# Scalar engine's schedule over the first three weight pairs of the normed projection stage (rough products, normalised splits, shared drain of the PSUM banks)

A Trainium2 kernel in raw Bass, reviewed for correctness before it was run.

## The reference

~~~python
import math
import jax, jax.numpy as jnp
from jax import lax
import numpy as np
D_MODEL = 1024
BATCH = 1
SEQ = 512
DEPTH = 1
GDN_HEADS = 4
GDN_HEAD_DIM = 128
GDN_WIDTH = GDN_HEADS * GDN_HEAD_DIM
CONV_WIDTH = 4
GDN_CHUNK = 64
DSA_HEADS = 4
DSA_HEAD_DIM = 128
DSA_WIDTH = DSA_HEADS * DSA_HEAD_DIM
Q_RANK = 256
KV_RANK = 256
IDX_HEADS = 16
IDX_DIM = 64
IDX_TOPK_MAX = 256
Q_BLOCK = 128
REL_BUCKETS = 32
REL_MAX_DIST = 1024
PEER_HEADS = 8
PEER_KEYS = 128
PEER_EXPERTS = PEER_KEYS * PEER_KEYS
PEER_KEY_DIM = 256
PEER_TOPK = 16
PEER_BLOCK = 128
MIX_WIDTH = GDN_WIDTH + DSA_WIDTH
IN_SPLIT_SIZES = (GDN_WIDTH, GDN_WIDTH, GDN_WIDTH, GDN_WIDTH, GDN_HEADS, GDN_HEADS,
                  Q_RANK, KV_RANK, IDX_DIM, IDX_HEADS)
IN_WIDTH = sum(IN_SPLIT_SIZES)
EPS = 1e-6
F32 = jnp.float32
kernel_name = "hybrid_gdn_dsa_peer_block"
def rms_norm(x, g):
    xf = x.astype(F32)
    y = xf * lax.rsqrt(jnp.mean(xf * xf, axis=-1, keepdims=True) + EPS)
    return (y * g.astype(F32)).astype(x.dtype)
def layer_norm(x, g, b):
    xf = x.astype(F32)
    mu = jnp.mean(xf, axis=-1, keepdims=True)
    xc = xf - mu
    y = xc * lax.rsqrt(jnp.mean(xc * xc, axis=-1, keepdims=True) + EPS)
    return (y * g.astype(F32) + b.astype(F32)).astype(x.dtype)
def l2_normalize(x):
    xf = x.astype(F32)
    return xf * lax.rsqrt(jnp.sum(xf * xf, axis=-1, keepdims=True) + EPS)
def causal_depthwise_conv(x, w):
    c = x.shape[-1]
    return lax.conv_general_dilated(
        x, w[:, None, :].astype(x.dtype), window_strides=(1,),
        padding=((CONV_WIDTH - 1, 0),), dimension_numbers=('NWC', 'WIO', 'NWC'),
        feature_group_count=c)
def gated_delta_rule(q, k, v, g, beta):
    bsz, t_len, h, dk = q.shape
    dv = v.shape[-1]
    c = GDN_CHUNK
    n = t_len // c
    q = q.astype(F32) * (dk ** -0.5)
    def chunk4(a):
        return a.astype(F32).reshape(bsz, n, c, h, a.shape[-1]).transpose(0, 3, 1, 2, 4)
    def chunk3(a):
        return a.astype(F32).reshape(bsz, n, c, h).transpose(0, 3, 1, 2)
    q, k, v = chunk4(q), chunk4(k), chunk4(v)
    g = jnp.cumsum(chunk3(g), axis=-1)
    beta = chunk3(beta)
    tril = jnp.tril(jnp.ones((c, c), dtype=bool))
    strict = jnp.tril(jnp.ones((c, c), dtype=bool), -1)
    decay = jnp.exp(jnp.where(tril, g[..., :, None] - g[..., None, :], -jnp.inf))
    k_beta = k * beta[..., None]
    v_beta = v * beta[..., None]
    a_mat = jnp.where(strict, jnp.einsum('bhncd,bhnsd->bhncs', k_beta, k) * decay, 0.0)
    eye = jnp.eye(c, dtype=F32)
    t_inv = lax.linalg.triangular_solve(a_mat + eye, jnp.broadcast_to(eye, a_mat.shape),
                                        left_side=True, lower=True, unit_diagonal=True)
    u = jnp.einsum('bhncs,bhnse->bhnce', t_inv, v_beta)
    w = jnp.einsum('bhncs,bhnsd->bhncd', t_inv, k_beta * jnp.exp(g)[..., None])
    attn = jnp.einsum('bhncd,bhnsd->bhncs', q, k) * decay
    def step(state, xs):
        q_c, k_c, u_c, w_c, g_c, a_c = xs
        v_new = u_c - jnp.einsum('bhcd,bhde->bhce', w_c, state)
        o_c = (jnp.einsum('bhcd,bhde->bhce', q_c * jnp.exp(g_c)[..., None], state)
               + jnp.einsum('bhcs,bhse->bhce', a_c, v_new))
        g_last = g_c[..., -1:]
        state = (state * jnp.exp(g_last)[..., None]
                 + jnp.einsum('bhcd,bhce->bhde', k_c * jnp.exp(g_last - g_c)[..., None], v_new))
        return state, o_c
    xs = (q.transpose(2, 0, 1, 3, 4), k.transpose(2, 0, 1, 3, 4), u.transpose(2, 0, 1, 3, 4),
          w.transpose(2, 0, 1, 3, 4), g.transpose(2, 0, 1, 3), attn.transpose(2, 0, 1, 3, 4))
    s0 = jnp.zeros((bsz, h, dk, dv), F32)
    _, o = lax.scan(step, s0, xs)
    return o.transpose(1, 0, 3, 2, 4).reshape(bsz, t_len, h, dv)
def gdn_mixer(q, k, v, z, a, b, conv_w, a_log, dt_bias, norm_g):
    bsz, t_len, _ = q.shape
    qkv = jax.nn.silu(causal_depthwise_conv(jnp.concatenate([q, k, v], axis=-1), conv_w))
    q, k, v = jnp.split(qkv, [GDN_WIDTH, 2 * GDN_WIDTH], axis=-1)
    q = l2_normalize(q.reshape(bsz, t_len, GDN_HEADS, GDN_HEAD_DIM))
    k = l2_normalize(k.reshape(bsz, t_len, GDN_HEADS, GDN_HEAD_DIM))
    v = v.reshape(bsz, t_len, GDN_HEADS, GDN_HEAD_DIM)
    g = -jnp.exp(a_log.astype(F32)) * jax.nn.softplus(a.astype(F32) + dt_bias.astype(F32))
    beta = jax.nn.sigmoid(b.astype(F32))
    o = gated_delta_rule(q, k, v, g, beta)
    o = rms_norm(o, norm_g) * jax.nn.silu(z.reshape(bsz, t_len, GDN_HEADS, GDN_HEAD_DIM).astype(F32))
    return o.reshape(bsz, t_len, GDN_WIDTH).astype(z.dtype)
def rel_bucket(dist):
    max_exact = REL_BUCKETS // 2
    n = jnp.maximum(dist, 0)
    nf = jnp.maximum(n, 1).astype(F32)
    large = max_exact + (jnp.log(nf / max_exact) / math.log(REL_MAX_DIST / max_exact)
                         * (REL_BUCKETS - max_exact)).astype(jnp.int32)
    large = jnp.minimum(large, REL_BUCKETS - 1)
    return jnp.where(n < max_exact, n, large)
def dsa_mixer(c_q, c_kv, k_idx, w_idx, q_norm_g, kv_norm_g, w_q_up, w_qidx_up, w_kv_up,
              idx_ln_g, idx_ln_b, rel_bias):
    bsz, t_len, _ = c_q.shape
    cq = rms_norm(c_q, q_norm_g)
    q = (cq @ w_q_up).reshape(bsz, t_len, DSA_HEADS, DSA_HEAD_DIM)
    q_idx = (cq @ w_qidx_up).reshape(bsz, t_len, IDX_HEADS, IDX_DIM)
    ckv = rms_norm(c_kv, kv_norm_g)
    kv = (ckv @ w_kv_up).reshape(bsz, t_len, DSA_HEADS, 2 * DSA_HEAD_DIM)
    k, v = kv[..., :DSA_HEAD_DIM], kv[..., DSA_HEAD_DIM:]
    k_idx = layer_norm(k_idx, idx_ln_g, idx_ln_b).astype(F32)
    w_idx = w_idx.astype(F32) * (IDX_HEADS ** -0.5 * IDX_DIM ** -0.5)
    topk = min(IDX_TOPK_MAX, t_len // 4)
    nb = t_len // Q_BLOCK
    scale = DSA_HEAD_DIM ** -0.5
    key_pos = jnp.arange(t_len)
    def blk(a):
        return a.reshape(bsz, nb, Q_BLOCK, *a.shape[2:]).swapaxes(0, 1)
    def attend_block(args):
        i, q_b, qi_b, wi_b = args
        t_pos = i * Q_BLOCK + jnp.arange(Q_BLOCK)
        causal = key_pos[None, :] <= t_pos[:, None]
        idx_logits = jnp.einsum('bthd,bsd->bths', qi_b.astype(F32), k_idx)
        score = jnp.einsum('bths,bth->bts', jax.nn.relu(idx_logits), wi_b)
        score = jnp.where(causal[None], score, -jnp.inf)
        _, sel = lax.top_k(score, topk)
        k_sel = jax.vmap(lambda kk, ii: kk[ii])(k, sel)
        v_sel = jax.vmap(lambda vv, ii: vv[ii])(v, sel)
        logits = jnp.einsum('bthd,btkhd->bhtk', q_b.astype(F32), k_sel.astype(F32)) * scale
        dist = t_pos[None, :, None] - sel
        bias = rel_bias[rel_bucket(dist)].astype(F32)
        logits = logits + bias.transpose(0, 3, 1, 2)
        logits = jnp.where((dist >= 0)[:, None], logits, -jnp.inf)
        p = jax.nn.softmax(logits, axis=-1)
        out = jnp.einsum('bhtk,btkhd->bthd', p, v_sel.astype(F32))
        return out.astype(q_b.dtype)
    outs = lax.map(attend_block, (jnp.arange(nb), blk(q), blk(q_idx), blk(w_idx)))
    return outs.swapaxes(0, 1).reshape(bsz, t_len, DSA_WIDTH)
def peer_ffn(h, w_query, sub_keys_1, sub_keys_2, expert_u, expert_v):
    bsz, t_len, d = h.shape
    nb = t_len // PEER_BLOCK
    n_tok = bsz * PEER_BLOCK
    half = PEER_KEY_DIM // 2
    hb = h.reshape(bsz, nb, PEER_BLOCK, d).swapaxes(0, 1).reshape(nb, n_tok, d)
    def block(xb):
        qy = (xb @ w_query).reshape(n_tok, PEER_HEADS, 2, half)
        s1 = jnp.einsum('nhd,hkd->nhk', qy[:, :, 0], sub_keys_1).astype(F32)
        s2 = jnp.einsum('nhd,hkd->nhk', qy[:, :, 1], sub_keys_2).astype(F32)
        v1, i1 = lax.top_k(s1, PEER_TOPK)
        v2, i2 = lax.top_k(s2, PEER_TOPK)
        cand = (v1[..., :, None] + v2[..., None, :]).reshape(n_tok, PEER_HEADS, PEER_TOPK * PEER_TOPK)
        cidx = (i1[..., :, None] * PEER_KEYS + i2[..., None, :]).reshape(n_tok, PEER_HEADS, PEER_TOPK * PEER_TOPK)
        top_s, pos = lax.top_k(cand, PEER_TOPK)
        eidx = jnp.take_along_axis(cidx, pos, axis=-1)
        gates = jax.nn.softmax(top_s, axis=-1)
        u = expert_u[eidx]
        vv = expert_v[eidx]
        act = jax.nn.gelu(jnp.einsum('nhkd,nd->nhk', u, xb).astype(F32), approximate=False)
        return jnp.einsum('nhk,nhkd->nd', (gates * act).astype(vv.dtype), vv)
    y = lax.map(block, hb)
    return y.reshape(nb, bsz, PEER_BLOCK, d).swapaxes(0, 1).reshape(bsz, t_len, d)
def setup_inputs(seed: int = 0) -> dict:
    key = jax.random.key(seed)
    ks = jax.random.split(key, 24)
    nrm = lambda k, shape, s: jax.random.normal(k, shape, F32) * s
    gain = lambda k, shape: 1.0 + 0.02 * jax.random.normal(k, shape, F32)
    dt = jnp.exp(jax.random.uniform(ks[4], (DEPTH, GDN_HEADS), F32, math.log(1e-3), math.log(1e-1)))
    return {
        "x": nrm(ks[0], (BATCH, SEQ, D_MODEL), 1.0),
        "ln1_g": gain(ks[1], (DEPTH, D_MODEL)),
        "w_in": nrm(ks[2], (DEPTH, D_MODEL, IN_WIDTH), D_MODEL ** -0.5),
        "conv_w": nrm(ks[3], (DEPTH, CONV_WIDTH, 3 * GDN_WIDTH), CONV_WIDTH ** -0.5),
        "a_log": jnp.log(jax.random.uniform(ks[5], (DEPTH, GDN_HEADS), F32, 1.0, 16.0)),
        "dt_bias": dt + jnp.log(-jnp.expm1(-dt)),
        "gdn_norm_g": gain(ks[6], (DEPTH, GDN_HEAD_DIM)),
        "q_norm_g": gain(ks[7], (DEPTH, Q_RANK)),
        "kv_norm_g": gain(ks[8], (DEPTH, KV_RANK)),
        "w_q_up": nrm(ks[9], (DEPTH, Q_RANK, DSA_WIDTH), Q_RANK ** -0.5),
        "w_qidx_up": nrm(ks[10], (DEPTH, Q_RANK, IDX_HEADS * IDX_DIM), Q_RANK ** -0.5),
        "w_kv_up": nrm(ks[11], (DEPTH, KV_RANK, 2 * DSA_WIDTH), KV_RANK ** -0.5),
        "idx_ln_g": gain(ks[12], (DEPTH, IDX_DIM)),
        "idx_ln_b": nrm(ks[13], (DEPTH, IDX_DIM), 0.02),
        "w_out": nrm(ks[14], (DEPTH, MIX_WIDTH, D_MODEL), MIX_WIDTH ** -0.5),
        "ln2_g": gain(ks[15], (DEPTH, D_MODEL)),
        "peer_w_query": nrm(ks[16], (DEPTH, D_MODEL, PEER_HEADS * PEER_KEY_DIM), D_MODEL ** -0.5),
        "peer_sub_keys_1": nrm(ks[17], (DEPTH, PEER_HEADS, PEER_KEYS, PEER_KEY_DIM // 2), (PEER_KEY_DIM // 2) ** -0.5),
        "peer_sub_keys_2": nrm(ks[18], (DEPTH, PEER_HEADS, PEER_KEYS, PEER_KEY_DIM // 2), (PEER_KEY_DIM // 2) ** -0.5),
        "peer_u": nrm(ks[19], (DEPTH, PEER_EXPERTS, D_MODEL), D_MODEL ** -0.5),
        "peer_v": nrm(ks[20], (DEPTH, PEER_EXPERTS, D_MODEL), PEER_HEADS ** -0.5),
        "rel_bias": nrm(ks[21], (REL_BUCKETS, DSA_HEADS), 0.5),
        "final_g": gain(ks[22], (D_MODEL,)),
    }
def reference(x, ln1_g, w_in, conv_w, a_log, dt_bias, gdn_norm_g, q_norm_g, kv_norm_g,
              w_q_up, w_qidx_up, w_kv_up, idx_ln_g, idx_ln_b, w_out, ln2_g, peer_w_query,
              peer_sub_keys_1, peer_sub_keys_2, peer_u, peer_v, rel_bias, final_g):
    offsets = [int(o) for o in np.cumsum(IN_SPLIT_SIZES)[:-1]]
    for l in range(DEPTH):
        h = rms_norm(x, ln1_g[l])
        proj = h @ w_in[l]
        gq, gk, gv, gz, ga, gb, cq, ckv, kidx, widx = jnp.split(proj, offsets, axis=-1)
        o_a = gdn_mixer(gq, gk, gv, gz, ga, gb, conv_w[l], a_log[l], dt_bias[l], gdn_norm_g[l])
        o_b = dsa_mixer(cq, ckv, kidx, widx, q_norm_g[l], kv_norm_g[l], w_q_up[l], w_qidx_up[l],
                        w_kv_up[l], idx_ln_g[l], idx_ln_b[l], rel_bias)
        x = x + jnp.concatenate([o_a, o_b], axis=-1) @ w_out[l]
        x = x + peer_ffn(rms_norm(x, ln2_g[l]), peer_w_query[l], peer_sub_keys_1[l],
                         peer_sub_keys_2[l], peer_u[l], peer_v[l])
    return rms_norm(x, final_g)
_drawn_inputs = setup_inputs
def setup_inputs(seed=0):
    import zlib
    import numpy as np
    out = dict(_drawn_inputs(seed))
    spreads = {}
    factors = {'gdn_norm_g': 21.178,
     'q_norm_g': 3.041,
     'kv_norm_g': 5.239,
     'idx_ln_g': 3.426,
     'idx_ln_b': 3.719,
     'final_g': 7.969,
     'ln2_g': 7.972}
    for name, (base, spread) in spreads.items():
        noise = np.random.default_rng([zlib.crc32(name.encode()), seed]).standard_normal(out[name].shape)
        drawn = base * np.exp(spread * noise) if base else spread * noise
        out[name] = __import__('jax').numpy.asarray(drawn.astype(out[name].dtype))
    for name, factor in factors.items():
        out[name] = (out[name] * factor).astype(out[name].dtype)
    return out
~~~

## The kernel before

This version deadlocked:

~~~text
DeadlockException: Deadlock detected!
simulate(): machine quiescent with 51 timeline(s) still parked — deadlock:
  core 0 I-1276: parked on DeviceAcquire { device: Engine { engine: Pool, component: WAIT_STAGE }, role: OTHER, parts: DeviceParts { mask: 65535, mode: 0 } }
  core 0 I-127: parked on SemWait { wait: SyncWait { sync_type: semaphore, id: 123, ant_name: Some("in_normed"), wait_mode: sem_ge_imm, wait_value: Some(7), wait_reg: None }, receive_overhead_ns: 8 }
  core 0 I-129: parked on DeviceAcquire { device: Engine { engine: Activation, component: WAIT_STAGE }, role: OTHER, parts: DeviceParts { mask: 65535, mode: 0 } }
  core 0 I-131: parked on DeviceAcquire { device: Engine { engine: Activation, component: WAIT_STAGE }, role: OTHER, parts: DeviceParts { mask: 65535, mode: 0 } }
  core 0 I-15413: parked on SemWait { wait: SyncWait { sync_type: semaphore, id: 111, ant_name: Some("in_w_low"), wait_mode: sem_ge_reg, wait_value: None, wait_reg: Some("SP_tmp_83") }, receive_overhead_ns: 0 }
  core 0 I-417: parked on SemWait { wait: SyncWait { sync_type: semaphore, id: 110, ant_name: Some("in_w_high"), wait_mode: sem_ge_imm, wait_value: Some(3), wait_reg: None }, receive_overhead_ns: 7 }
  core 0 I-419: parked on DeviceAcquire { device: Engine { engine: DVE, component: WAIT_STAGE }, role: OTHER, parts: DeviceParts { mask: 65535, mode: 0 } }
[cut]
~~~

Parts that the change does not touch are left out, as marked.

~~~python
from contextlib import ExitStack
import math
import numpy as np
import concourse.bass as bass
from concourse import mybir
F32 = mybir.dt.float32
F32R = mybir.dt.float32r
U32 = mybir.dt.uint32
BF16 = mybir.dt.bfloat16
ACT = mybir.ActivationFunctionType
ALU = mybir.AluOpType
AX = mybir.AxisListType
P = 128
T = 512
NB = T // P
D = 1024
DC = D // P
H = 4
CONV = 4
CHUNK = 64
NCH = T // CHUNK
RANK = 256
IH, IDIM = 16, 64
TOPK = 128
BUCKETS = 32
PH, PK, PTOP = 8, 128, 16
CH = 32
EPS = 1e-6
PAD = CONV - 1
OWN = NB - 1
EARLY_DOTS = 104
DENSE = NB - 1
TD = DENSE * P
QKV_T = 3 * H
Z0, CQ0, CKV0, KI0, AB0 = 12, 16, 18, 20, 21
NPROJ = 22
NEG = -1e30
TAKEN = -3.0e38
OUT_OF_REACH = -2.0e38
C_ID, C_ONES, C_CUM, C_SAME, C_HALF0, C_ANTI, C_IOTA, C_CHUNKS = 0, 1, 2, 3, 4, 6, 7, 8
LEVELS = 6
K_ID, K_FAR, K_NEAR, K_CUM, K_M0, K_MT = 0, 1, 2, 3, 4, 5
C_N = C_CHUNKS + (K_MT + LEVELS + 1) // 2
FAR = 1e30
V_LN1, V_LN2, V_FIN, V_CONV, V_GDN, V_QN, V_KVN, V_IG, V_IB, V_EPS, V_ALOG, V_DTB, V_QK, V_ROWS, V_N = (
    0, 8, 16, 24, 72, 73, 75, 77, 78, 79, 80, 84, 88, 96, 96 + 2 * 16)
CAND_ROWS = ((0, 1, 16), (1, 2, 8), (2, 4, 5), (4, 8, 3), (8, 16, 1))
STARTS_OF = tuple(sum((b - a) * w for a, b, w in CAND_ROWS[:k]) for k in range(len(CAND_ROWS)))
CANDS = sum((b - a) * w for a, b, w in CAND_ROWS)
def constants():
    r, c = np.arange(P)[:, None], np.arange(P)[None, :]
    same = r // CHUNK == c // CHUNK
    t = np.zeros((P, C_N, P), np.float32)
    t[:, C_ID] = r == c
    t[:, C_ONES] = 1
    t[:, C_CUM] = same & (r <= c)
    t[:, C_SAME] = same
    t[:, C_HALF0] = (r < CHUNK) & (c >= 0)
    t[:, C_HALF0 + 1] = (r >= CHUNK) & (c >= 0)
    t[:, C_ANTI] = r + c == P - 1
    t[:, C_IOTA] = c + 0 * r
    chunk = t[:, C_CHUNKS:].reshape(P, -1, CHUNK)
    r, c = r % CHUNK, c[:, :CHUNK]
    chunk[:, K_ID] = r == c
    chunk[:, K_FAR] = FAR * (c >= r)
    chunk[:, K_NEAR] = -FAR * (c < r)
    chunk[:, K_CUM] = r <= c
    for level in range(LEVELS):
        w = 1 << level
        low = lambda r, c: (r // (2 * w) == c // (2 * w)) & (r // w % 2 == 1) & (c // w % 2 == 0)
        if level == 0:
            chunk[:, K_M0] = low(r, c)
        chunk[:, K_MT + level] = low(c, r)
    t[:, C_CHUNKS:] = chunk.reshape(P, -1, P)
    return t.reshape(P, C_N * P)
def bucket_rows():
    dist = T - 1 - np.arange(T + P)
    n = np.maximum(dist, 0)
    exact = BUCKETS // 2
    nf = np.maximum(n, 1).astype(np.float32)
    large = exact + (np.log(nf / np.float32(exact)) / np.float32(math.log(1024 / exact))
                     * np.float32(BUCKETS - exact)).astype(np.int32)
    b = np.where(n < exact, n, np.minimum(large, BUCKETS - 1))
    return (b[None, :] == np.arange(BUCKETS)[:, None]).astype(np.float32)
def row_tables():
    starts = np.array([at + k * w for at, (a, b, w) in zip(STARTS_OF, CAND_ROWS) for k in range(b - a)])
    steps = np.diff(starts, prepend=0)
    order = np.concatenate([np.arange(0, PTOP, 2), np.arange(1, PTOP, 2)])
    return np.concatenate([starts[order], steps[order]]).astype(np.float32)
class Tables:
    def __init__(self, nc, outer):
        self.nc = nc
        self.held = []
        self.bank = [outer.enter_context(nc.psum_tensor(f"bank{i}", [P, T], F32)) for i in range(6)]
        self.pair = outer.enter_context(nc.psum_tensor("bank67", [P, 2 * T], F32))
        self.bank += [self.pair[:, k * T:(k + 1) * T] for k in range(2)]
        self.cst = outer.enter_context(nc.sbuf_tensor("cst", [P, C_N * P], F32))
        self.vec = outer.enter_context(nc.sbuf_tensor("vec", [P, V_N], F32))
    def sem(self, name):
        self.held.append(self.nc.alloc_semaphore(name=name))
        return self.held[-1]
    def free_semaphores(self):
        self.nc.clear_and_free_semaphores(self.held)
        self.nc.all_engine_barrier()
        self.held = []
    def c(self, k, n=1):
        return self.cst[:, k * P:(k + n) * P]
    def chunk(self, k, n=1):
        return self.cst[:, C_CHUNKS * P + k * CHUNK:C_CHUNKS * P + (k + n) * CHUNK]
    def per_block(self, k):
        return self.chunk(k).unsqueeze(1).to_broadcast([P, NB, CHUNK])
def blocks(ap):
    return ap.rearrange("p (b c) -> p b c", b=NB)
def pairs(eng, cuts, body, lead=0):
    for k, (a, b) in enumerate(zip(cuts, cuts[1:])):
        for u in range(a, min(b, lead)):
            body(u, k)
        a = max(a, lead)
        if b - a == 1:
            body(a, k)
        elif b > a:
            with eng.Fori(a, b) as u:
                body(u, k)
def normed_stage(t, tag, w_d, n, source, gain, hi, lo, rough, dest, y, square, side=None, fetch=None, then=None):
    nc = t.nc
    LEAD = 3
    loaded = [t.sem(f"{tag}_loaded{s}") for s in range(2)]
    (w_high, w_low, summed, stored, high, low, rough_high, rough_low, squared, squared_odd, added, rooted, inverted,
     normed) = (t.sem(f"{tag}_{k}") for k in (
         "w_high", "w_low", "summed", "stored", "high", "low", "rough_high", "rough_low", "squared", "squared_odd",
         "added", "rooted", "inverted", "normed"))
    side = side(stored) if side else {}
    if fetch:
        arrived = [t.sem(f"{tag}_arrived{c}") for c in range(DC // 2)]
        ones_in, gains_in, rest_in = (t.sem(f"{tag}_{k}") for k in ("ones_in", "gains_in", "rest_in"))
        norm_cols = slice(0, (C_ONES + 1) * P)
    plain = ((0, 1, n // 2), lambda u, s, k: None)
    def early(u):
        return isinstance(u, int) and u < LEAD
    def bank(u, s):
        return t.bank[4 + s if isinstance(u, int) and u == 1 else s]
    with ExitStack() as ctx:
        raw = ctx.enter_context(nc.sbuf_tensor(f"{tag}_raw", [P, 2, D], F32))
        whi = ctx.enter_context(nc.sbuf_tensor(f"{tag}_whi", [P, 2, D], F32R))
        wlo = ctx.enter_context(nc.sbuf_tensor(f"{tag}_wlo", [P, 2, D], F32R))
        inv = ctx.enter_context(nc.sbuf_tensor(f"{tag}_inv", [P, T], F32))[:]
        if y is None:
            slots = [side["spare"][:, k, :] for k in range(2)]
        else:
            slots = [y[:, c, :] for c in range(DC)]
        weight = lambda c: t.vec[:, gain + c:gain + c + 1]
        with nc.Block() as block:
            @block.sync
            def _(sp):
                def load(u, k):
                    for s in range(2):
                        if not (isinstance(u, int) and u == 0):
                            sp.wait_ge(w_low, 2 * u + s - 1)
                        sp.dma_start(raw[:, s, :], w_d[2 * u + s]).then_inc(loaded[s], 16)
                if fetch:
                    x_d, cst_d, vec_d = fetch
                    sp.dma_start(t.vec[:], vec_d).then_inc(gains_in, 16)
                    sp.dma_start(source[:, 0:2, :], x_d[:, 0:2, :]).then_inc(arrived[0], 16)
                    sp.dma_start(raw[:, 0, :], w_d[0]).then_inc(loaded[0], 16)
                    for c in range(1, DC // 2):
                        sp.dma_start(source[:, 2 * c:2 * c + 2, :], x_d[:, 2 * c:2 * c + 2, :]).then_inc(arrived[c], 16)
                    sp.dma_start(raw[:, 1, :], w_d[1]).then_inc(loaded[1], 16)
                    sp.dma_start(t.cst[:, norm_cols], cst_d[:, norm_cols]).then_inc(ones_in, 16)
                else:
                    load(0, 0)
                pairs(sp, (1, n // 2), load)
                if fetch:
                    rest = slice(norm_cols.stop, C_N * P)
                    sp.dma_start(t.cst[:, rest], cst_d[:, rest]).then_inc(rest_in, 16)
                    sp.wait_ge(rest_in, 16)
                if then:
                    then(sp)
            @block.scalar
            def _(act):
                a = nc.scalar.activation
                cuts, other = side.get("scalar", plain)
                def w_split(u, s):
                    act.wait_ge(loaded[s], 16 * (u + 1))
                    if not (isinstance(u, int) and u == 0):
                        act.wait_ge(summed, 2 * u + s - 1)
                    a(whi[:, s, :], raw[:, s, :], ACT.Copy).then_inc(w_high, 1)
                def store(u, s):
                    act.wait_ge(summed, 2 * u + s + 1)
                    a(dest(2 * u + s), t.bank[s][:], ACT.Copy).then_inc(stored, 1)
                def highs(cs):
                    for c in cs:
                        act.wait_ge(normed, c + 1)
                        a(hi[:, c, :], slots[c % len(slots)], ACT.Copy).then_inc(high, 1)
                def pair(u, k):
                    for s in range(2):
                        w_split(u, s)
                        if early(u):
                            if u == 0 and s == 0:
                                for c in range(DC):
                                    if fetch and c == 0:
                                        act.wait_ge(gains_in, 16)
                                    if fetch and c % 2 == 0:
                                        act.wait_ge(arrived[c // 2], 16)
                                    a(rough[0][:, c, :], source[:, c, :], ACT.Copy, scale=weight(c)).then_inc(rough_high, 1)
                                    if c % 2 == 0:
                                        a(square[:, c, :], source[:, c, :], ACT.Square).then_inc(squared, 1)
                            elif u == 1 and s == 0:
                                act.wait_ge(added, 1)
                                a(inv, t.bank[7][:], ACT.Ln, scale=1.0 / D,
                                  bias=t.vec[:, V_EPS:V_EPS + 1]).then_inc(rooted, 1)
                                act.wait_ge(rooted, 1)
                                a(inv, inv, ACT.Exp, scale=-0.5).then_inc(inverted, 1)
                            elif u == 1:
                                highs(range(0, DC // 2))
                            else:
                                highs(range(4 + 2 * s, 6 + 2 * s))
                        elif not (isinstance(u, int) and u == LEAD):
                            store(u - 1, s)
                        other(u, s, k)
                pairs(act, cuts, pair, LEAD + 1)
                store(n // 2 - 1, 0)
                store(n // 2 - 1, 1)
            @block.vector
            def _(dve):
                cuts, other = side.get("vector", plain)
                stt = nc.vector.scalar_tensor_tensor
                def w_rest(u, s):
                    dve.wait_ge(w_high, 2 * u + s + 1)
                    nc.vector.tensor_tensor(wlo[:, s, :], raw[:, s, :], whi[:, s, :].bitcast(F32),
                                            ALU.subtract).then_inc(w_low, 1)
                def store(u, s):
                    dve.wait_ge(summed, 2 * u + s + 1)
                    nc.vector.tensor_tensor(dest(2 * u + s), bank(u, s)[:], inv, ALU.mult).then_inc(stored, 1)
                def norms(cs):
                    for c in cs:
                        if c >= len(slots):
                            dve.wait_ge(low, c - len(slots) + 1)
                        stt(slots[c % len(slots)], source[:, c, :], weight(c), inv, ALU.mult, ALU.mult).then_inc(normed, 1)
                def pair(u, k):
                    for s in range(2):
                        w_rest(u, s)
                        if isinstance(u, int) and 1 <= u <= LEAD:
                            if u == 1 and s == 0:
                                dve.wait_ge(inverted, 1)
                            store(u - 1, s)
                            if u < 3:
                                norms(range(4 * (u - 1) + 2 * s, 4 * (u - 1) + 2 * s + 2))
                        elif isinstance(u, int) and u == 0 and s == 0:
                            for c in range(DC):
                                dve.wait_ge(rough_high, c + 1)
                                stt(rough[1][:, c, :], source[:, c, :], weight(c), rough[0][:, c, :].bitcast(F32),
                                    ALU.mult, ALU.subtract).then_inc(rough_low, 1)
                        other(u, s, k)
                pairs(dve, cuts, pair, LEAD + 1)
            @block.gpsimd
            def _(pool):
                for c in range(1, DC, 2):
                    if fetch:
                        pool.wait_ge(arrived[c // 2], 16)
                    nc.gpsimd.tensor_tensor(square[:, c, :], source[:, c, :], source[:, c, :],
                                            ALU.mult).then_inc(squared_odd, 1)
                for c in range(DC):
                    pool.wait_ge(high, c + 1)
                    nc.gpsimd.tensor_tensor(lo[:, c, :], slots[c % len(slots)], hi[:, c, :].bitcast(F32),
                                            ALU.subtract).then_inc(low, 1)
            @block.tensor
            def _(pe):
                mm = nc.tensor.matmul
                cuts, other = side.get("tensor", plain)
                def pair(u, k):
                    for s in range(2):
                        pe.wait_ge(w_low, 2 * u + s + 1)
                        if not (isinstance(u, int) and u < 2):
                            pe.wait_ge(stored, 2 * u + s - 1)
                        if isinstance(u, int) and u == LEAD and s == 0:
                            pe.wait_ge(low, DC)
                        for c in range(DC):
                            w = slice(c * P, (c + 1) * P)
                            if isinstance(u, int) and u == 0 and s == 0:
                                pe.wait_ge(rough_low, c + 1)
                            high_c, low_c = (rough[0][:, c, :], rough[1][:, c, :]) if early(u) else (hi[:, c, :], lo[:, c, :])
                            mm(bank(u, s)[:], whi[:, s, w], high_c, start=c == 0, stop=False)
                            mm(bank(u, s)[:], whi[:, s, w], low_c, start=False, stop=False)
                            last = mm(bank(u, s)[:], wlo[:, s, w], high_c, start=False, stop=c == DC - 1)
                        last.then_inc(summed, 1)
                        if isinstance(u, int) and u == 0 and s == 0:
                            if fetch:
                                pe.wait_ge(ones_in, 16)
                            for c in range(DC):
                                pe.wait_ge(squared_odd if c % 2 else squared, c // 2 + 1)
                                last = mm(t.bank[7][:], t.c(C_ONES), square[:, c, :], start=c == 0, stop=c == DC - 1)
                            last.then_inc(added, 1)
                        other(u, s, k)
                pairs(pe, cuts, pair, LEAD + 1)
def project_stage(t, tag, w_d, n, source, hi, lo, dest, add):
    nc = t.nc
    loaded = [t.sem(f"{tag}_loaded{s}") for s in range(2)]
    w_high, w_low, summed, stored, high, low, low_odd = (
        t.sem(f"{tag}_{k}") for k in ("w_high", "w_low", "summed", "stored", "high", "low", "low_odd"))
    cuts = (0, 1, n // 2)
    with ExitStack() as ctx:
        raw = ctx.enter_context(nc.sbuf_tensor(f"{tag}_raw", [P, 2, D], F32))
        whi = ctx.enter_context(nc.sbuf_tensor(f"{tag}_whi", [P, 2, D], F32R))
        wlo = ctx.enter_context(nc.sbuf_tensor(f"{tag}_wlo", [P, 2, D], F32R))
        with nc.Block() as block:
            @block.sync
            def _(sp):
                def load(u, k):
                    for s in range(2):
                        if k:
                            sp.wait_ge(w_low, 2 * u + s - 1)
                        sp.dma_start(raw[:, s, :], w_d[2 * u + s]).then_inc(loaded[s], 16)
                pairs(sp, cuts, load)
            @block.scalar
            def _(act):
                a = nc.scalar.activation
                def pair(u, k):
                    for s in range(2):
                        act.wait_ge(loaded[s], 16 * (u + 1))
                        if k:
                            act.wait_ge(summed, 2 * u + s - 1)
                        a(whi[:, s, :], raw[:, s, :], ACT.Copy).then_inc(w_high, 1)
                    if k == 0:
                        for c in range(DC):
                            a(hi[:, c, :], source[:, c, :], ACT.Copy).then_inc(high, 1)
                pairs(act, cuts, pair)
            @block.vector
            def _(dve):
                def minus(out, whole, part, done):
                    nc.vector.tensor_tensor(out, whole, part.bitcast(F32), ALU.subtract).then_inc(done, 1)
                def store(u, s):
                    dve.wait_ge(summed, 2 * u + s + 1)
                    nc.vector.tensor_tensor(dest(2 * u + s), add(2 * u + s), t.bank[s][:], ALU.add).then_inc(stored, 1)
                def pair(u, k):
                    for s in range(2):
                        dve.wait_ge(w_high, 2 * u + s + 1)
                        minus(wlo[:, s, :], raw[:, s, :], whi[:, s, :], w_low)
                        if k:
                            store(u - 1, s)
                    if k == 0:
                        for c in range(0, DC, 2):
                            dve.wait_ge(high, c + 1)
                            minus(lo[:, c, :], source[:, c, :], hi[:, c, :], low)
                pairs(dve, cuts, pair)
                store(n // 2 - 1, 0)
                store(n // 2 - 1, 1)
            @block.gpsimd
            def _(pool):
                for c in range(1, DC, 2):
                    pool.wait_ge(high, c + 1)
                    nc.gpsimd.tensor_tensor(lo[:, c, :], source[:, c, :], hi[:, c, :].bitcast(F32),
                                            ALU.subtract).then_inc(low_odd, 1)
            @block.tensor
            def _(pe):
                mm = nc.tensor.matmul
                def pair(u, k):
                    for s in range(2):
                        pe.wait_ge(w_low, 2 * u + s + 1)
                        if k:
                            pe.wait_ge(stored, 2 * u + s - 1)
                        for c in range(DC):
                            w = slice(c * P, (c + 1) * P)
                            if k == 0 and s == 0:
                                pe.wait_ge(low_odd if c % 2 else low, c // 2 + 1)
                            mm(t.bank[s][:], whi[:, s, w], hi[:, c, :], start=c == 0, stop=False)
                            mm(t.bank[s][:], whi[:, s, w], lo[:, c, :], start=False, stop=False)
                            last = mm(t.bank[s][:], wlo[:, s, w], hi[:, c, :], start=False, stop=c == DC - 1)
                        last.then_inc(summed, 1)
                pairs(pe, cuts, pair)
def convolution(t, proj, conv, sq, root):
    nc = t.nc
    taps, silu, squared, sumsq, rooted, inverted, normed = (
        t.sem("conv_" + k) for k in ("taps", "silu", "squared", "sumsq", "rooted", "inverted", "normed"))
    v = t.vec
    NQKV, NPAIR = QKV_T // 2, NPROJ // 2
    def side(stored):
        def vector(u, s, k):
            if k in (1, 2):
                j = 2 * (u - 1) + s
                for tap in range(CONV):
                    weight = v[:, bass.ds(V_CONV + j * CONV + tap, 1)]
                    if tap == 0:
                        nc.vector.wait_ge(stored, j + 1)
                        nc.vector.tensor_scalar(conv[:, j, :], proj[:, j, 0:T], weight, None,
                                                ALU.mult).then_inc(taps, 1)
                    else:
                        nc.vector.wait_ge(taps, CONV * j + tap)
                        nc.vector.scalar_tensor_tensor(conv[:, j, :], proj[:, j, tap:tap + T], weight, conv[:, j, :],
                                                       ALU.mult, ALU.add).then_inc(taps, 1)
            elif k == 3:
                j = 2 * (u - NQKV - 1) + s
                nc.vector.wait_ge(rooted, j + 1)
                nc.vector.reciprocal(root[:, s, :], root[:, s, :]).then_inc(inverted, 1)
                nc.vector.wait_ge(inverted, j + 1)
                nc.vector.scalar_tensor_tensor(conv[:, j, :], conv[:, j, :], v[:, bass.ds(V_QK + j, 1)],
                                               root[:, s, :], ALU.mult, ALU.mult).then_inc(normed, 1)
        def scalar(u, s, k):
            if k in (2, 3, 4):
                j = 2 * (u - 2) + s
                nc.scalar.wait_ge(taps, CONV * (j + 1))
                nc.scalar.activation(conv[:, j, :], conv[:, j, :], ACT.Silu).then_inc(silu, 1)
                if k == 2:
                    nc.scalar.wait_ge(silu, j + 1)
                    nc.scalar.activation(sq[:, j, :], conv[:, j, :], ACT.Square).then_inc(squared, 1)
            if k in (4, 5):
                j = 2 * (u - 1) + s
                nc.scalar.wait_ge(stored, j + 1)
                z = proj[:, j, PAD:PAD + T]
                nc.scalar.activation(z, z, ACT.Silu).then_inc(silu, 1)
            if k in (4, 5, 6):
                j = 2 * (u - NQKV - 1) + s
                nc.scalar.wait_ge(sumsq, j + 1)
                if k != 4:
                    nc.scalar.wait_ge(normed, j - 1)
                nc.scalar.activation(root[:, s, :], t.bank[2 + s][:], ACT.Sqrt,
# ... lines 416 to 428 left out
def mixer_stage(t, proj, conv, mix, wqi, a_in):
# ... lines 430 to 441 left out
    W = T + P
    ROUNDS = TOPK // 8
    NIDX = IH // 2
    NUP = NIDX + 3 * H
    assert ROUNDS == IH == 4 * H
    units = [(b, h) for b in range(NB) for h in range(H)]
    LEVEL_SUMS = {(1, 3): range(0, 4), (2, 1): range(4, 8), (2, 3): range(8, 12), (3, 1): range(12, 16)}
    LEVEL_BEST = {(3, 3): (1, 0, 2), (4, 1): (1, 2, 4), (4, 3): (1, 4, 6), (5, 1): (1, 6, 8), (5, 3): (1, 8, 10)}
    CHUNK_BEST = (((1, 10, 12), (1, 12, 13)), ((1, 13, 15), (1, 15, 16)), ((2, 0, 2), (2, 2, 4)), ((2, 4, 6), (2, 6, 8)),
                  ((2, 8, 12), (2, 12, 16)), ((3, 0, 3), (3, 3, 6)), ((3, 6, 9), (3, 9, 12)), ((3, 12, 14), (3, 14, 16)))
    with ExitStack() as ctx:
        def sb(name, shape):
            return ctx.enter_context(nc.sbuf_tensor("gdn_" + name, shape, F32))
# ... lines 455 to 470 left out
        HALF = NB * CHUNK
# ... lines 472 to 508 left out
        with nc.Block() as block:
# ... lines 510 to 537 left out
            def _(dve):
# ... lines 539 to 545 left out
                def accumulate(q):
                    b, i = of_block(q)
                    S = (b + 1) * P
# ... lines 549 to 703 left out
                def probabilities(u):
                    S = (units[u][0] + 1) * P
# ... lines 706 to 722 left out
            def _(act):
# ... lines 724 to 732 left out
                def rectify(q):
                    S = (of_block(q)[0] + 1) * P
                    act.wait_ge(s["dots"], q + 1)
                    if q >= IH:
                        act.wait_ge(s["score"], max(IH, q - 7))
                    elif q >= 6:
                        act.wait_ge(s["score"], q - 5)
                    bank = t.bank[q % 4 if q >= IH else 2 + q % 2]
# ... lines 741 to 793 left out
                for n in range(NCH):
# ... lines 795 to 804 left out
                    if n < 3:
                        for q in range(IH + 8 * n + 8, IH + 8 * n + 12):
                            rectify(q)
                    elif n < 7:
                        for m in range(3 * n - 9, 3 * n - 6):
                            take_up(NIDX + m)
# ... lines 811 to 820 left out
                def exps(u):
                    S = (units[u][0] + 1) * P
# ... lines 823 to 833 left out
                for u, (b, h) in enumerate(units):
                    S = (b + 1) * P
# ... lines 836 to 845 left out
            def _(pe):
# ... lines 847 to 894 left out
                def up_project(n):
# ... lines 896 to 911 left out
                    for c in range(2):
                        if m < 0:
                            left, right = wqi[:, c, n * P:(n + 1) * P], lat[:, c, :]
                        elif m >= 2 * H:
                            b = m - 2 * H
                            left, right = lat[:, 2 + c, b * P:(b + 1) * P], wkv[:, c, 1, :]
                        elif m % 2:
                            left, right = wkv[:, c, 0, m // 2 * P:(m // 2 + 1) * P], lat[:, 2 + c, :]
                        else:
# ... lines 921 to 923 left out
                def index_dots(q):
                    b, i = of_block(q)
                    S = (b + 1) * P
# ... lines 927 to 964 left out
                for level in range(1, LEVELS):
                    done = H * (level - 1)
                    for h in range(H):
                        pe.wait_ge(s["mt"], done + h + 1)
                        if level > 1:
                            pe.wait_ge(s["level"], done - H + h + 1)
                        elif h == 0:
                            pe.wait_ge(s["up_out"], NIDX)
                        if h >= 2:
# ... lines 974 to 1014 left out
                for n in range(NCH):
# ... lines 1016 to 1046 left out
                    if n < 3:
                        for q in range(IH + 8 * n + 8, IH + 8 * n + 12):
                            index_dots(q)
                    elif n < 7:
                        if n == 3:
                            pe.wait_ge(s["wq"], 16)
# ... lines 1053 to 1096 left out
def route_stage(t, qy, y, hi, lo, raw, front, back, u_d, gates_d, active_d, v_d, eidx, w_own, ahead):
    nc = t.nc
    N = PK
    BODY, BODIES = 16, (4, DENSE, 1)
    BRIDGE = 4
    START = (0, NB * BODY + BRIDGE, (NB + DENSE) * BODY + BRIDGE, NB * BODY)
    LAST = N - START[2]
    TOK = 8
    RING = 4
    DOTS = (16, 16, 8)
    FIRST_DOT = (0, 48, 96)
# ... lines 1108 to 1116 left out
    with ExitStack() as ctx:
        def sb(name, shape, dt=F32):
            return ctx.enter_context(nc.sbuf_tensor("rt_" + name, shape, dt))
# ... lines 1120 to 1123 left out
        SLOTS = PH * PTOP
# ... lines 1125 to 1172 left out
        with nc.Block() as block:
# ... lines 1174 to 1210 left out
            def _(act):
# ... lines 1212 to 1246 left out
                def step(phase, i, j, head):
# ... lines 1248 to 1267 left out
                    if phase == 1:
                        if j >= 2:
                            move(i, j - 2, head)
                        elif not head:
                            move(i - 1, BODY + j - 2, False)
                        if j >= 2 and not (head and j < 5):
                            send(i, j - 2)
                        elif j < 2 and not head:
                            send(i - 1, BODY + j - 2)
                    if phase == 2:
# ... lines 1278 to 1538 left out
def value_stage(t, raw, v_d, gates_d, active_d, w_own, ahead):
    nc = t.nc
    N = PK
    RING = 4
# ... lines 1543 to 1547 left out
    SLOTS = PH * PTOP
    LATE = 4 * (SLOTS - EARLY_DOTS)
    v_high, v_low, gated, w_high, w_low, second, added, zeroed = (
        t.sem("va_" + k) for k in ("v_high", "v_low", "gated", "w_high", "w_low", "second", "added", "zeroed"))
    with ExitStack() as ctx:
        def sb(name, shape, dt=F32):
            return ctx.enter_context(nc.sbuf_tensor("va_" + name, shape, dt))
# ... lines 1555 to 1672 left out
def final_stage(t, x, gain, out_d):
# ... lines 1674 to 1676 left out
    with ExitStack() as ctx:
        sq = ctx.enter_context(nc.sbuf_tensor("final_sq", [P, DC, T], F32))
        y = ctx.enter_context(nc.sbuf_tensor("final_y", [P, DC, T], F32))
        log = ctx.enter_context(nc.sbuf_tensor("final_log", [P, T], F32))
        inv = ctx.enter_context(nc.sbuf_tensor("final_inv", [P, T], F32))
# ... lines 1682 to 1714 left out
def peer_buffers(t, sb, qy, y, u_rows, v_rows, eidx):
    RING = 4
# ... lines 1717 to 1739 left out
def build(nc, a):
    with ExitStack() as outer:
        t = Tables(nc, outer)
        x = outer.enter_context(nc.sbuf_tensor("x_stream", [P, DC, T], F32))
        with ExitStack() as inner:
            proj = inner.enter_context(nc.sbuf_tensor("proj", [P, NPROJ, PAD + T + 1], F32))
            conv = inner.enter_context(nc.sbuf_tensor("conv", [P, QKV_T, T], F32))
# ... lines 1747 to 1751 left out
            with ExitStack() as split:
                hi, lo, rough_hi, rough_lo = (split.enter_context(nc.sbuf_tensor(k, [P, DC, T], F32R))
                                              for k in ("h1_hi", "h1_lo", "x_hi", "x_lo"))
                squares = split.enter_context(nc.sbuf_tensor("squares", [P, DC, T], F32))
                conv_root = split.enter_context(nc.sbuf_tensor("conv_root", [P, 2, T], F32))
# ... lines 1757 to 1760 left out
            mix = inner.enter_context(nc.sbuf_tensor("mix", [P, 2 * H, T], F32))
            wqi = inner.enter_context(nc.sbuf_tensor("w_qidx", [P, 2, IH * IDIM], F32))
            mixer_stage(t, proj, conv, mix, wqi, a)
            with ExitStack() as split:
                hi = split.enter_context(nc.sbuf_tensor("mix_hi", [P, DC, T], F32R))
                lo = split.enter_context(nc.sbuf_tensor("mix_lo", [P, DC, T], F32R))
                project_stage(t, "out", a["w_out"], DC, mix, hi, lo, lambda i: x[:, i, :], lambda i: x[:, i, :])
        t.free_semaphores()
        with ExitStack() as peer:
            eidx = peer.enter_context(nc.sbuf_tensor("own_experts", [P, PH * PTOP], U32))
            w_own = peer.enter_context(nc.sbuf_tensor("own_weights", [P, PH * PTOP], F32))
            hi = peer.enter_context(nc.sbuf_tensor("h2_hi", [P, DC, T], F32R))
            lo = peer.enter_context(nc.sbuf_tensor("h2_lo", [P, DC, T], F32R))
            qy = peer.enter_context(nc.sbuf_tensor("qy", [P, 2 * PH, T], F32))
            raw = peer.enter_context(nc.sbuf_tensor("raw", [P, 4, D], F32))
            front = peer.enter_context(nc.sbuf_tensor("front", [P, PK * CH], F32))
            y = peer.enter_context(nc.sbuf_tensor("h2", [P, DC, T], F32))
            ahead = peer_buffers(t, lambda name, shape, dt: peer.enter_context(nc.sbuf_tensor(name, shape, dt)), qy, y,
# ... lines 1779 to 1783 left out
            with ExitStack() as split:
                rough = [split.enter_context(nc.sbuf_tensor(k, [P, DC, T], F32R)) for k in ("x2_hi", "x2_lo")]
                normed_stage(t, "query", a["w_query"], 2 * PH, x, V_LN2, hi, lo, rough, lambda i: qy[:, i, :], y, y,
                             then=first_tiles)
            back = peer.enter_context(nc.sbuf_tensor("back", [P, PK * CH], F32))
# ... lines 1789 to 1836 left out
def kernel(**inputs):
# ... lines 1838 to 1841 left out
    a = {k: nc.dram_tensor(k + "_dram", v.shape, F32, kind="ExternalInput").ap() for k, v in arrays.items()}
    a["out"] = nc.dram_tensor("out_dram", (P, DC, T), F32, kind="ExternalOutput").ap()
    a["strip"] = nc.dram_tensor("strip_scratch", (H, T + P), F32).ap()
    a["active"] = nc.dram_tensor("active_scratch", (PK, P, TD), F32).ap()
    a["gates"] = nc.dram_tensor("gates_scratch", (P, TD // CH, PK, CH), F32).ap()
# ... lines 1847 to 1851 left out
~~~

## The change

The stage projects the raw `x * gain` for the first `LEAD = 3` weight pairs while the RMS statistics are still being formed, and the Vector engine scales those results by `inv` as it drains them. In the same trips the Scalar engine splits weights, computes `inv` at pair 1, and casts the eight normalised rows into `hi`, four at the end of pair 1 and two in each half of pair 2. The edit ties the last group of casts to pair 2, so pair 0's second half only splits its weights. From pair 3 on, the products use `hi`/`lo`, and the Scalar engine drains them with plain copies.

~~~diff
--- before.py
+++ after.py
@@ -211,9 +211,9 @@
                                 act.wait_ge(rooted, 1)
                                 a(inv, inv, ACT.Exp, scale=-0.5).then_inc(inverted, 1)
                             elif u == 1:
                                 highs(range(0, DC // 2))
-                            else:
+                            elif u == 2:
                                 highs(range(4 + 2 * s, 6 + 2 * s))
                         elif not (isinstance(u, int) and u == LEAD):
                             store(u - 1, s)
                         other(u, s, k)
~~~

## The check

The check is the build for the chip, then a run in the instruction-level simulator with its race detector on. The run must end, and the outputs must be finite and agree with the reference within bounds. The ways it can end:

A. it passes
B. a data race: two accesses to the same memory (SBUF, PSUM or DRAM) that nothing orders, a PSUM bank conflict among them
C. a semaphore race: a wait that different increments can meet, or an increment or clear that is not ordered with a wait and can change what the wait sees
D. deadlock or hang: instructions wait on each other for ever, whether the build finds the cycle, the simulator stops, or the run times out
E. NaN or inf turns up in an output or on the way
F. wrong values: finite, but they differ from the reference by more than the check allows
G. a read of memory that was never written or still holds another tile's data, or an access out of bounds
H. the build refuses the kernel: no space, an operand or instruction that the hardware rules do not allow, or a check of the builder such as low-precision accumulation
I. the chip stops the program with an error

## The review, before the run

**The old stall.** Before the edit, `u == 0, s == 1` fell into `else` and ran `highs(range(6, 8))`, which waits for `in_normed >= 7`. That is the parked wait in the report. With `elif u == 2`, the casts are rows 0–3 at (1,1), rows 4–5 at (2,0) and rows 6–7 at (2,1). Each row is cast once, so `high` reaches 8.

**Walk for deadlock, "in" stage.**
- ACT (1,0) needs `summed >= 1` and `added >= 1`. PE gives both after pair (0,0), since Pool's squares come before its `high` waits. Safe.
- If the slots are two spare rows, `norms` waits for `low >= c - 1`. Rows 2–3 at DVE (1,1) need `high` 1–2, which ACT gives after `w_split(1,1)`. Rows 4–5 need `low` 3–4, and rows 6–7 need `low` 5–6. All arrive.
- DVE (2,0) needs `w_high >= 5`. ACT gives it after row 3, which needs `normed >= 4` from DVE (1,1). No cycle.
- PE (3,0) needs `low >= 8`, `w_low >= 7` and `stored >= 5`. All arrive.
- ACT's convolution work at u=3 needs `taps` 12 and 16, produced by DVE at u=2. Safe.

**Buffers.**
- `raw` is refilled after `w_low >= 2u+s-1`. `whi` is rewritten after `summed >= 2u+s-1`, and `wlo` follows through `w_high`. Safe.
- Pair 1 uses banks 4 and 5, and the statistic uses bank 7, which is read after `added`. Safe.
- In the query stage `square` and the slots are both `y`. DVE overwrites it after `inverted`, which follows `added`. Safe.
- Numerics: the first three pairs are scaled by `inv` per token, and later pairs use normalised rows. The two are equivalent.
- The edit changes no allocation, and the earlier version already reached simulation.

**Least trusted: `stored`, raised by two engines.** DVE drains pairs 0, 1 and 2 (`1 <= u <= LEAD`, `store(u - 1, s)`), which is six increments. ACT drains from pair 3, starting at u=4 with `store(3, 0)`, the intended seventh. PE waits with `pe.wait_ge(stored, 2 * u + s - 1)`.

At pair (3,1) that wait is `stored >= 6`. It should mean that DVE's `store(2,1)` has emptied bank 1, which the pair is about to overwrite.

ACT's `store(3,0)` waits for `summed >= 7`, meaning PE finished (3,0), and (3,0) waited only for `stored >= 5`. The ACT instruction before it, `w_split(4,0)`, adds `loaded[0] >= 80`. SP issues that load after `w_low >= 7`, which DVE raises at (3,0).

DVE's sixth store comes later in its program: `store(2,0)`, four taps for row 4, `w_rest(3,1)`, then `store(2,1)`. `w_low >= 8`, which PE (3,1) also awaits, is raised just before that store. ACT's `taps >= 16` at u=3 dates from DVE's u=2.

`low >= 8` does not close the gap either. The last `norms` runs at DVE (2,1), right after `store(1,1)`. It orders the first four DVE drains before pair 3, but not the sixth.

So increments six (DVE) and seven (ACT) are unordered. Five DVE stores plus ACT's `store(3,0)` also satisfy `stored >= 6`, and PE could then write bank 1 while DVE still reads it. The convolution's own DVE wait, `wait_ge(stored, j + 1)` with j=5, is ambiguous in the same way before it reads `proj` row 5.

In time the DVE store probably wins: PE's (3,0) runs 24 matmuls and ACT then splits 1024 columns. Values would probably be right, but a race detector asks for order. Elsewhere the file separates counters by engine (`squared`/`squared_odd`, `low`/`low_odd`). The query stage repeats the pattern.

The Trainium skill's PSUM page says a write and a read by different engines in one bank and quadrant at the same time raise an error. That is the hazard this wait must exclude.

Chances: A 25%, B 7%, C 59%, D 4%, E 1%, F 2%, G 1%, H 1%, I 0%.

Forecast: C.

## The result

The version failed with a semaphore race.

~~~text
SemaphoreRace: Activation (I-211) increments semaphore 113:in_stored from 6 to 7 and is not ordered after DVE (I-492)'s wait for it >= 6, which can be met by DVE (I-490) (incremented it to 6) and also by this update: on hardware the wait may pass after either.
~~~

## The repair

A later version passed the same check. Against the failing version:

~~~diff
--- before.py
+++ after.py
@@ -209,21 +209,23 @@
                                 a(inv, t.bank[7][:], ACT.Ln, scale=1.0 / D,
                                   bias=t.vec[:, V_EPS:V_EPS + 1]).then_inc(rooted, 1)
                                 act.wait_ge(rooted, 1)
                                 a(inv, inv, ACT.Exp, scale=-0.5).then_inc(inverted, 1)
                             elif u == 1:
                                 highs(range(0, DC // 2))
                             elif u == 2:
                                 highs(range(4 + 2 * s, 6 + 2 * s))
                         elif not (isinstance(u, int) and u == LEAD):
+                            if isinstance(u, int) and u == LEAD + 1 and s == 0:
+                                act.wait_ge(stored, 2 * LEAD)
                             store(u - 1, s)
                         other(u, s, k)
-                pairs(act, cuts, pair, LEAD + 1)
+                pairs(act, cuts, pair, LEAD + 2)
                 store(n // 2 - 1, 0)
                 store(n // 2 - 1, 1)
             @block.vector
             def _(dve):
                 cuts, other = side.get("vector", plain)
                 stt = nc.vector.scalar_tensor_tensor
                 def w_rest(u, s):
                     dve.wait_ge(w_high, 2 * u + s + 1)
                     nc.vector.tensor_tensor(wlo[:, s, :], raw[:, s, :], whi[:, s, :].bitcast(F32),
~~~

## Why

**The fault.** In this stage one semaphore, `stored`, is raised by two engines. The Vector engine raises it from `if isinstance(u, int) and 1 <= u <= LEAD:` followed by `store(u - 1, s)`. With `LEAD = 3` that is six increments, for pairs 0, 1 and 2, and the sixth is `store(2, 1)` in trip (3,1). The Scalar engine takes over in trip (4,0) with `store(3, 0)`, whose increment is meant to be the seventh. Nothing makes the seventh come after the sixth.

**Why nothing orders them.** Before `store(3, 0)`, the Scalar engine's own waits in trip (4,0) are these:
- `loaded[0] >= 80` and `summed >= 7`, in `w_split`;
- `summed >= 7` again, in `store`.

The seventh `summed` says that TensorE finished pair (3,0). That pair waited only for `stored >= 5`, `w_low >= 7` and `low >= DC`. The load was issued after `w_low >= 7`. All of these can hold while DVE is still short of `store(2, 1)`. After its fifth store, DVE still has the four taps of row 4 and `w_rest(3, 1)` to go through.

The value 5 is safe. TensorE waited for it before (3,0), so it was reached before the Scalar engine's first drain. The printed waits for 7 are safe as well. DVE raises the count six times at most, so 7 needs the Scalar engine's first drain, and both waits come after DVE's sixth store: DVE's own through its waits on `taps` for row 5, and TensorE's at (4,0) through `w_low >= 9`. Only 6 is ambiguous.

**The message.** "Activation (I-211) increments semaphore 113:in_stored from 6 to 7" matches `store(3, 0)`. DVE's wait for 6 is the convolution's `nc.vector.wait_ge(stored, j + 1)` with j = 2·(3−1)+1 = 5, in trip (3,1). It directly follows the `store(2, 1)` that raised the count to 6. In the simulated run the increments came in the intended order. The checker objects because five DVE stores plus the Scalar engine's one would also have satisfied the wait.

TensorE's `pe.wait_ge(stored, 2 * u + s - 1)` at (3,1) is also a wait for 6 and has the same weakness. The report does not name it.

**Relation to the change.** `elif u == 2` did not create the race. It ended the earlier stall, in which trip (0,1) ran `highs(range(6, 8))` and waited for `normed >= 7`. The shared counter was already there in the shown code, and the run now got far enough to reach it.

**The repair.** `act.wait_ge(stored, 2 * LEAD)` before `store(3, 0)` is the cure. The Scalar engine has not yet raised `stored` at that point, so 6 can only come from DVE's six stores. The later increment to 7 is therefore ordered after the sixth. Any wait for 6 then means what it was written to mean, both DVE's and TensorE's, and the same code serves the query stage. This is real ordering and does more than quiet the check.

Changing `LEAD + 1` to `LEAD + 2` in the Scalar engine's `pairs` call is needed for it. With the old value, trip 4 runs inside `Fori`, `u` is not a Python int, and the new condition would never hold. Every line the repair changes serves this purpose.

**Not settled.** No run shows whether the checker would have flagged TensorE's wait, or the query stage, had the DVE report not come first. The Scalar engine's cuts for the convolution are left out, so trip 4 as the first looped trip rests on the printed `pairs` call and on the count of increments.

## On a chip

The ordering is missing from the program itself, so harm is possible: if DVE fell behind, TensorE could write bank 1 while DVE still reads it, which the Trainium skill's PSUM page says raises a collision error with mostly wrong data in colliding reads. DVE's wait could also pass before its own last store has landed, and the Trainium skill's VectorE page measures stale same-engine reads without a semaphore. The simulated run had the increments in the intended order, and nothing shown says how often a chip would reverse them.

## The review in hindsight

The forecast was right, and the step that decided it was counting `stored` per engine: six DVE drains, then the Scalar engine's `store(3,0)` as "the intended seventh". It then listed everything that `store(3,0)` waits for and found that none of it implies the sixth DVE store. It also checked `low >= 8` and showed that this orders only the first four drains.

One difference of emphasis: it led with TensorE's wait at pair (3,1) and gave DVE's convolution wait "in the same way" a single sentence, while the tool named the DVE wait. Both are waits for 6 and have the same cause, so this is no error of reasoning. The easily missed point is that an engine's wait on its own increment can become ambiguous once another engine raises the same counter without being ordered after that increment.

## What to carry to other kernels

When one semaphore is handed from one engine to another in the middle of a sequence, list every wait whose value lies at the handover. Ask whether the new engine's first increment is ordered after the old engine's last; if it is not, let the new engine wait for the full count of the old one before its own first increment, and check that the old engine can reach that count without anything the new engine does after the wait. Include waits by the very engine that made the earlier increments. When an edit removes a deadlock, review the code behind the old stall as if it were new, because no run may have reached it.
